# A change to a kernel

A Trainium2 kernel in raw Bass. Each change is traced through the code before it is run; then its result is given, and at the end why.

## The inputs

From the reference program:

~~~python
D_MODEL = 1024
BATCH = 1
SEQ = 512
DEPTH = 1
DEC_BATCH = 8
DEC_SEQ = 1
PAST_LEN = 2048
PAGE_SIZE = 128
PLE_DIM = 256
D_FF = 2816
EPS = 1e-6
H_GLA = 4
DK_GLA = 64
DV_GLA = 128
GLA_RANK = 16
GLA_GATE_TEMP = 16.0
GLA_CHUNK = 64
H_NSA = 8
G_NSA = 2
R_NSA = H_NSA // G_NSA
D_NSA = 64
CMP_LEN = 32
CMP_STRIDE = 16
CMP_HIDDEN = 128
SEL_BLOCK = 64
N_SELECT = 16
WINDOW = 512
Q_BLOCK = 128
FORCE_SCORE = 1e4
NEG_INF = -1e30
ATTN_SCALE = D_NSA ** -0.5
ROPE_THETA = 500000.0
ROPE_DIM = D_NSA // 4
MIX_WIDTH = H_GLA * DV_GLA + H_NSA * D_NSA
IN_SPLITS = (H_GLA * DK_GLA, H_GLA * DK_GLA, H_GLA * DV_GLA, H_GLA * DV_GLA, GLA_RANK,
             H_NSA * D_NSA, 6 * G_NSA * D_NSA, 3 * H_NSA)
IN_COLS = sum(IN_SPLITS)
kernel_name = 'hymba_gla_nsa_macaron_decoder_step'
~~~

The reference program's inputs, by name, type and shape:

~~~text
x_prompt: float32 [1, 512, 1024]
x_sample: float32 [8, 1, 1024]
cache_nsa: float32 [1, 160, 128, 4, 2, 64]
state_win: float32 [1, 8, 512, 2, 2, 64]
state_gla: float32 [1, 8, 4, 64, 128]
page_table: int32 [8, 16]
p_prompt: float32 [1, 1, 512, 256]
p_sample: float32 [1, 8, 1, 256]
ffn1_norm_pre: float32 [1, 1024]
ffn1_norm_post: float32 [1, 1024]
ffn1_w_in: float32 [1, 1024, 5632]
ffn1_w_out: float32 [1, 2816, 1024]
mix_norm_pre: float32 [1, 1024]
mix_norm_post: float32 [1, 1024]
w_mix_in: float32 [1, 1024, 2856]
w_gla_a2: float32 [1, 16, 256]
b_gla_a: float32 [1, 256]
gla_out_norm: float32 [1, 128]
cmp_pos_k: float32 [1, 32, 64]
w_cmp_k1: float32 [1, 2048, 128]
w_cmp_k2: float32 [1, 128, 64]
cmp_pos_v: float32 [1, 32, 64]
w_cmp_v1: float32 [1, 2048, 128]
w_cmp_v2: float32 [1, 128, 64]
w_mix_out: float32 [1, 1024, 1024]
ffn2_norm_pre: float32 [1, 1024]
ffn2_norm_post: float32 [1, 1024]
ffn2_w_in: float32 [1, 1024, 5632]
ffn2_w_out: float32 [1, 2816, 1024]
ple_norm_pre: float32 [1, 1024]
ple_w_gate: float32 [1, 1024, 1024]
ple_w_proj: float32 [1, 256, 1024]
ple_norm_post: float32 [1, 1024]
~~~

## The kernel

This version passes the check below. Parts that the changes do not touch are left out, as marked.

~~~python
from contextlib import ExitStack
import numpy as np
import concourse.bass as bass
from concourse import mybir
F32 = mybir.dt.float32
I32 = mybir.dt.int32
ACT = mybir.ActivationFunctionType
ALU = mybir.AluOpType
AX_X = mybir.AxisListType.X
P = 128
D_MODEL, D_FF, PLE_DIM = 1024, 2816, 256
SEQ, NB = 512, 8
T = SEQ + NB
HT = T // 2
KC = D_MODEL // P
FC = D_FF // P
GW = 256
EPS = 1e-6
H_GLA, DK, DV, RANK = 4, 64, 128, 16
H_NSA, G, R, D = 8, 2, 4, 64
PAST, PAGE = 2048, 128
# ... lines 22 to 24 left out
NCP = (SEQ - CMP_LEN) // STRIDE + 1
NCS = (PAST + 1 - CMP_LEN) // STRIDE + 1
NSB = PAST // SELB + 1
SCALE = D ** -0.5
NEG = -1e30
# ... lines 30 to 33 left out
QG, KG, VG, RG, QN, KCM, VCM, KSL, VSL, KWN, VWN = 0, 2, 4, 8, 12, 16, 17, 18, 19, 20, 21
NT = SEQ // P
# ... lines 36 to 47 left out
    rc, rs, sw = np.ones((P, T), f), np.zeros((P, T), f), np.zeros((P, P), f)
# ... lines 49 to 68 left out
    c["earlier"] = np.tile((np.arange(NSB)[None, :] < np.arange(NSB)[:, None]).astype(f).reshape(1, -1), (NB * H_NSA, 1))
# ... lines 70 to 72 left out
def build(nc, ins, outs, consts):
    ctx = ExitStack()
    with ctx:
        def sb(name, cols, dt=F32, parts=P):
            return ctx.enter_context(nc.sbuf_tensor(name, [parts, cols], dt))
        def sem(name):
            return ctx.enter_context(nc.semaphore(name))
        banks = ctx.enter_context(nc.psum_tensor("banks", [P, 8, 512], F32))
# ... lines 81 to 89 left out
        def at(o, *dims):
            n = int(np.prod(dims))
            v = arena[:, o:o + n]
            if len(dims) == 1:
                return v
            names = "abcde"[:len(dims)]
            return v.rearrange(f"p ({' '.join(names)}) -> p {' '.join(names)}",
                               **{k: d for k, d in zip(names, dims)})
        o_h, o_n, o_hid = cut(KC * T), cut(KC * T), cut(FC * T)
        o_win, o_wout = cut(2 * 2 * KC * GW), cut(2 * FC * GW)
# ... lines 100 to 102 left out
        hid = at(o_hid, FC, T)
        win = at(o_win, 4, KC, GW)
        wout = at(o_wout, 2, FC, GW)
        ident = at(cut(P), P)
        ones = at(cut(P), P)
        causal_t = at(cut(P), P)
# ... lines 109 to 114 left out
        sq2 = at(cut(2 * T), 2, T)
        ssum = at(cut(T), T)
        rs = at(cut(T), T)
        small = at(cut(64), 64)
        eps_col = small[:, 0:1]
# ... lines 120 to 129 left out
        vts = at(cut(H_GLA * DV), H_GLA * DV)[0:NB]
        ag = at(cut(T), T)
        wa2 = at(cut(256), 256)
        la = at(cut(2 * T), 2, T)
# ... lines 134 to 151 left out
        xs_ = at(o_win + 4096, 16, P)
        vtok = at(o_win + 6144, NT, H_GLA * DV)
        qr = at(o_n, R, T)
        ssel = at(o_n + R * T, PAST + 1)[0:64]
        o_b = o_wout
        gb = at(o_b, 2, SEQ)
        e1, e2 = at(o_b + 1024, 2, SEQ), at(o_b + 2048, 2, SEQ)
        kft = at(o_b + 3072, NT, 2, P)
        gs, gsd = at(o_b + 4096, 2, DV), at(o_b + 4352, 2, DV)
        att = at(o_b + 4608, H_GLA, P)
        cp = at(o_b + 5120, G, R, NCP)
        ptc = at(o_b + 5368, G, R * P)
# ... lines 164 to 171 stand in the diff
        o_m = o_hid + VWN * T
# ... lines 173 to 200 left out
        dve_step, act_step, pool_step = sem("dve_step"), sem("act_step"), sem("pool_step")
# ... lines 202 to 204 left out
        def pair(b):
            return banks[:, b:b + 2, 0:HT]
        def halves(v):
            return v.rearrange("p (a t) -> p a t", a=2)
# ... lines 209 to 259 left out
        qcur_ready, sel_scored = sem("qcur_ready"), sem("sel_scored")
# ... lines 261 to 304 left out
        kvr_made, kvr_begun = sem("kvr_made"), sem("kvr_begun")
# ... lines 306 to 516 left out
        def act_gelu(act, bank, kind, n):
            act.activation(hk[:, kind, 0:2 * n], banks[:, bank, 0:2 * n], ACT.Gelu_apprx_tanh,
                           bias=ckv[:, kind:kind + 1]).then_inc(ring_a, 1)
# ... lines 520 to 562 left out
        kwin_turned, kwt_made, win_scored = sem("kwin_turned"), sem("kwt_made"), sem("win_scored")
        rest_scored = sem("rest_scored")
        kwts = at(o_wout + 4096, 2, 512)
        def sp_window(sp):
            for b in range(NB):
                if b >= 2:
# ... lines 569 to 574 stand in the diff
                    pe.wait_ge(kwin_loaded[b % 2], 16 * (b // 2 + 1))
# ... lines 576 to 588 stand in the diff
                    mm.then_inc(win_scored, 1)
            for col, key in ((0, KWN), (1, KSL)):
                for b in range(NB):
                    pe.matmul(banks[0:64, 3, col:col + 1], at(o_qbrot, 9, 64)[:, b], hid[:, key, SEQ + b:SEQ + b + 1],
                              start=(b == 0), stop=(b == NB - 1))
# ... lines 594 to 605 stand in the diff
        new2 = small[0:64, 32:34]
# ... lines 607 to 615 stand in the diff
        imp1_ready, imp1_kept, imp_ready = sem("imp1_ready"), sem("imp1_kept"), sem("imp_ready")
        win_max, win_exp, win_probs = sem("win_max"), sem("win_exp"), sem("win_probs")
        sel_max, sel_exp, sel_probs = sem("sel_max"), sem("sel_exp"), sem("sel_probs")
        p_turned, pt_made = sem("p_turned"), sem("pt_made")
# ... lines 620 to 635 stand in the diff
            link(dve.tensor_reduce(st[:, 0:1], banks[0:64, 3, 8:8 + NCS], X, ALU.max))
            dve.tensor_scalar(st[:, 1:2], st[:, 0:1], -SCALE, None, ALU.mult).then_inc(cmp_max, 1)
            link(dve.tensor_copy(sw[:, 1:WINDOW], banks[0:64, 2, 1:WINDOW]))
            link(dve.memset(sw[:, 0:1], NEG))
# ... lines 640 to 645 stand in the diff
            dve.tensor_scalar(pcg, pcs, gates_h[:, 0:1], None, ALU.mult).then_inc(cmp_probs, 1)
            dve.wait_ge(win_exp, 1)
            link(dve.reciprocal(st[:, 7:8], st[:, 6:7]))
# ... lines 649 to 654 stand in the diff
            link(dve.tensor_tensor(imp, banks[0:64, 1, 0:NSB], forced[0:64, 0], ALU.mult))
            link(dve.tensor_tensor(imp, imp, forced[0:64, 1], ALU.add))
# ... lines 657 to 718 stand in the diff
        a_ready, att_made, o_ready, o_kept = sem("a_ready"), sem("att_made"), sem("o_ready"), sem("o_kept")
# ... lines 720 to 726 stand in the diff
                    dve.tensor_tensor_scan(gb[:, hp, x], la[:, hp, x], la[:, hp, x], 0.0, ALU.add, ALU.bypass).then_inc(dscan, 1)
            dve.wait_ge(dscan, 8)
            for hp in range(2):
                for c in range(NT):
# ... lines 731 to 778 stand in the diff
                link(dve.reciprocal(v, v))
                link(dve.scalar_tensor_tensor(out=hid[:, VG + h], in0=hid[:, VG + h], scalar=cols[:, COL_GO:COL_GO + 1],
# ... lines 781 to 808 stand in the diff
                act.activation(hid[:, RG + h], hid[:, RG + h], ACT.Silu).then_inc(gsilu, 1)
            for h in range(H_GLA):
                if h >= 2:
                    act.wait_ge(gstat, h - 1)
                act.activation(sq2[:, h % 2], hid[:, VG + h], ACT.Square).then_inc(gsq, 1)
            for h in range(H_GLA):
# ... lines 815 to 823 stand in the diff
                    for hp in range(2):
# ... lines 825 to 881 stand in the diff
            for r in range(R):
                UNITS += [("s", i, r), ("w", i, r)]
        before = lambda u, kinds: sum(x[0] in kinds for x in UNITS[:u])
        s_scored, c_read, c_sub, m_made, p_made = (sem("s_scored"), sem("c_read"), sem("c_sub"), sem("m_made"), sem("p_made"))
        c_exp, p_scaled, t_done, pt_kept, pv_done = sem("c_exp"), sem("p_scaled"), sem("t_done"), sem("pt_kept"), sem("pv_done")
# ... lines 887 to 893 stand in the diff
            if u >= 2:
# ... lines 895 to 897 left out
                else:
                    pe.wait_ge(p_made, 2 * (before(u - 2, "sw") + 1))
            for g in range(G):
                rows_ = slice(D * g, D * g + D)
                b = 2 * (u % 2) + g
                if kind == "c":
                    for r in range(R):
                        mm = pe.matmul(banks[:, b, r * NCP:(r + 1) * NCP], hid[rows_, QN + r, q], kct[rows_, NB, 0:NCP],
                                       start=True, stop=True)
                else:
                    key = hid[rows_, KSL if kind == "s" else KWN, 0:(i + 1) * P]
                    mm = pe.matmul(banks[:, b, 0:(i + 1) * P], qr[rows_, r, q], key, start=True, stop=True)
            mm.then_inc(s_scored, 1)
        def pe_turn_probs(pe, u):
# ... lines 912 to 915 left out
            for g in range(G):
                if kind == "c":
                    for r in range(R):
                        tr = pe.transpose(banks[0:NCP, 4 + g, r * P:(r + 1) * P], cp[:, g, r], ident)
                else:
                    for j in range(i + 1):
                        tr = pe.transpose(banks[:, 4 + g, j * P:(j + 1) * P], pr[:, u % 2, g, j * P:(j + 1) * P], ident)
            tr.then_inc(t_done, 1)
        def pe_values(pe, u):
# ... lines 925 to 930 left out
            for g in range(G):
# ... lines 932 to 935 left out
                for j in range(i + 1):
                    mm = pe.matmul(o, kvtok[:, j, 3 if kind == "s" else 5, D * g:D * g + D],
                                   prt[:, u % 2, g, j * P:(j + 1) * P], start=False, stop=(kind == "w" and j == i),
# ... lines 939 to 946 stand in the diff
            assert len(UNITS) == 4 + 4 * NB
# ... lines 948 to 954 left out
                    pe_values(pe, u - 1)
# ... lines 956 to 962 stand in the diff
                dve.wait_ge(s_scored, u + 1)
                if kind == "c":
                    if i:
                        dve.wait_ge(t_done, u - 2 * R)
                    add = cmp_add[:, i].unsqueeze(1).broadcast_to([P, R, NCP])
                    for g in range(G):
                        dve.tensor_tensor(cp[:, g], banks[:, b + g, 0:R * NCP].rearrange("p (r n) -> p r n", r=R), add,
                                          ALU.add).then_inc(c_read, 1)
                    dve.wait_ge(c_read, 2 * (i + 1))
                    c8 = cp.rearrange("p g r n -> p (g r) n")
                    link(dve.tensor_reduce(amx8, c8, AX_X, ALU.max))
                    dve.tensor_tensor(c8, c8, amx8.unsqueeze(2).broadcast_to([P, G * R, NCP]), ALU.subtract).then_inc(c_sub, 1)
                else:
# ... lines 976 to 979 left out
                    dve.tensor_scalar(anm[:, m], amx[:, m], -SCALE, None, ALU.mult).then_inc(m_made, 1)
# ... lines 981 to 1064 left out
        def add(pe, o, w, x, start=False, stop=False):
# ... lines 1066 to 1070 left out
        def pe_sample_values(pe, b, part):
# ... lines 1072 to 1077 left out
            mm = add(pe, o, vwbuf[s][:, part], ptw[:, part, 8 * b:8 * b + 8])
# ... lines 1079 to 1097 left out
        def pool_stores(pool):
            pool.wait_ge(kept_a, 8)
            pool.wait_ge(kept_v, 7)
            rp = outs["nsa_rows_prompt"].rearrange("l b (i p) k g d -> p (l b i) (k g d)", p=P)
            pool.dma_start(rp, kvtok[:, :, 0:4].rearrange("p i k c -> p i (k c)")).then_inc(rows_stored, 16)
            wpo = outs["win_prompt"].rearrange("l b (i p) k g d -> p (l b i) (k g d)", p=P)
            pool.dma_start(wpo, kvtok[:, :, 4:6].rearrange("p i k c -> p i (k c)")).then_inc(rows_stored, 16)
            pool.dma_start(outs["nsa_rows_sample"].rearrange("l b s k g d -> (l b s) (k g d)"),
                           kvs[:, 0:4].rearrange("p k c -> p (k c)")).then_inc(rows_stored, 16)
            ws = outs["win_sample"].rearrange("l b s k g d -> (l b) s (k g d)")
            pool.dma_start(ws[:, WINDOW - 1, :], kvs[:, 4:6].rearrange("p k c -> p (k c)")).then_inc(rows_stored, 16)
            pool.wait_ge(gates_made, 1)
            pool.dma_start(gates_h, gates_s.rearrange("b (h k) -> b h k", k=3)).then_inc(gates_moved, 16)
# ... lines 1111 to 1124 stand in the diff
        def sp_out_first(sp):
# ... lines 1126 to 1128 left out
        def sp_out_weights(sp, groups):
            wo = ins["w_mix_out"][0]
            for q in groups:
                sp.wait_ge(rest_scored, 1) if q < 2 else sp.wait_ge(pv_done, 2 * R * NT)
                c = slice(q * GW, (q + 1) * GW)
# ... lines 1134 to 1137 left out
        def sp_rest(sp):
            sp.wait_ge(rows_stored, 80)
            sp.wait_ge(so_ready, 1)
            sp.wait_ge(pv_done, 2 * R * NT)
            sp.dma_start(pstage[:, 0:4], ins["p_prompt"][0, 0].rearrange("(i p) d -> p i d", p=P)).then_inc(p_loaded, 16)
            sp.dma_start(pstage[0:NB, 4], ins["p_sample"][0].rearrange("b s d -> (b s) d")).then_inc(p_loaded, 16)
            sp.wait_ge(st_stored, 32)
            sp_ffn_out(sp, 1, ins["ffn2_w_out"][0], first=True)
            sp_ffn_in(sp, 1, ins["ffn2_w_in"][0], lambda e: e.wait_ge(y_ready, 16))
# ... lines 1147 to 1231 left out
        def pe_outputs(pe):
            pe.wait_ge(h_ready, 5 * KC)
            pe.wait_ge(rs_read, 8)
            for i in range(NT + 1):
# ... lines 1236 to 1239 left out
                for c in range(KC):
                    tr = pe.transpose(banks[0:m, 2 * (i % 2) + c // 4, c % 4 * P:(c % 4 + 1) * P], hT[:, c, i * P:i * P + m], ident)
# ... lines 1242 to 1250 left out
        def _(sp):
# ... lines 1252 to 1259 left out
            sp.dma_start(rows[COL_BA:COL_BA + 2], ins["b_gla_a"][0].rearrange("(k p) -> k p", p=P)).then_inc(rows_loaded, 16)
            for o, name in ((COL_PK, "cmp_pos_k"), (COL_PV, "cmp_pos_v")):
                sp.dma_start(rows[o:o + 16], ins[name][0].rearrange("(m t) d -> m (t d)", t=2)).then_inc(rows_loaded, 16)
            sp.dma_start(causal_t, consts["causal_t"]).then_inc(const_loaded, 16)
            sp.dma_start(causal_add, consts["causal_add"]).then_inc(const_loaded, 16)
# ... lines 1265 to 1282 left out
                    sp.dma_start(win[:, j % 4], wm[:, :, c0:c0 + GW]).then_inc(win_loaded[j % 4], 16)
# ... lines 1284 to 1290 stand in the diff
            sp_rest(sp)
        def pe_pre_stats(pe, k):
            for c in range(KC):
                pe.wait_ge(sq_ready, KC * k + c + 1)
                for a in range(2):
                    last = pe.matmul(banks[:, a, 0:HT], ones[:, :], sq[:, c, a * HT:(a + 1) * HT],
                                     start=(c == 0), stop=(c == KC - 1))
            last.then_inc(stat_ready, 1)
        def pe_post_stats(pe, k):
            pe.wait_ge(ssum_ready, k + 1)
            for a in range(2):
                last = pe.matmul(banks[:, a, 0:HT], ones[:, :], ssum[:, a * HT:(a + 1) * HT], start=True, stop=True)
# ... lines 1303 to 1340 left out
        def _(pe):
# ... lines 1342 to 1352 left out
            pe.transpose(banks[:, 6, 0:NCOL], at(o_n, P)[0:NCOL], ident[0:NCOL, 0:NCOL]).then_inc(cols_turned, 1)
# ... lines 1354 to 1375 left out
            pe_turn(pe)
# ... lines 1377 to 1384 stand in the diff
            pe_ffn(pe, 1)
# ... lines 1386 to 1392 left out
        def act_root(act, k):
            act.wait_ge(stat_ready, k + 1)
            act.activation(halves(rs), pair(0), ACT.Sqrt, bias=eps_col).then_inc(rs_read, 1)
# ... lines 1396 to 1399 left out
        def act_ffn(act, n):
            def chunk(k, c, first=False):
# ... lines 1402 to 1404 left out
                act.activation(halves(gtmp2 if c else gtmp), pair(4 * c), ACT.Silu).then_inc(silu_ready, 1)
# ... lines 1406 to 1411 left out
        def act_keep_y(act, phase):
            y0 = Y0[phase]
            for m in range(KC):
# ... lines 1415 to 1418 left out
                act.activation(halves(sq2[:, m % 2]), pair(2 * (m % 4)), ACT.Square).then_inc(y_kept, 1)
        @block.scalar
        def _(act):
            steps = [0]
            def link(ins_):
                steps[0] += 1
                ins_.then_inc(act_step, 1)
                act.wait_ge(act_step, steps[0])
                return ins_
# ... lines 1428 to 1433 left out
            for m in range(0, 2 * PROJ_G, 2):
                act.wait_ge(proj_ready, m + 1)
                act.activation(halves(hid[:, m]), pair(2 * (m % 4)), ACT.Copy).then_inc(proj_kept_a, 1)
            act_mixer_prep(act, link)
# ... lines 1438 to 1446 stand in the diff
            act_embedding(act)
# ... lines 1448 to 1455 left out
            keep_outputs(act, lambda o, i: act.activation(o, i, ACT.Copy), yo_a, 0)
        def dve_helpers(dve):
            steps = [0]
            def link(ins_):
                steps[0] += 1
                ins_.then_inc(dve_step, 1)
                dve.wait_ge(dve_step, steps[0])
# ... lines 1463 to 1482 left out
        def dve_post_norm(dve, link, k, gi, y=None):
# ... lines 1484 to 1502 left out
        def _(dve):
            link = dve_helpers(dve)
            link(dve.memset(eps_col, EPS))
            dve.memset(ones, 1.0 / D_MODEL).then_inc(init_done, 1)
            dve.wait_ge(x_turned, 1)
            link(dve.tensor_copy(hT[:, :, SEQ:T], banks[:, 7, 0:KC * NB].rearrange("p (c t) -> p c t", c=KC)))
            for c in range(KC):
                dve.wait_ge(x_turned, c + 1)
                dve.tensor_copy(hT[:, c, 0:SEQ], banks[:, c % 4, :]).then_inc(h_ready, 1)
            dve.wait_ge(cols_turned, 1)
            link(dve.tensor_copy(cols, banks[:, 6, 0:NCOL]))
            for gi in (1, 5):
                link(dve.tensor_scalar(gains[:, gi], gains[:, gi], 0.5, None, ALU.mult))
# ... lines 1516 to 1522 left out
            for m in range(1, 2 * PROJ_G, 2):
                dve.wait_ge(proj_ready, m + 1)
                dve.tensor_copy(halves(hid[:, m]), pair(2 * (m % 4))).then_inc(proj_kept_v, 1)
# ... lines 1526 to 1533 stand in the diff
            dve_post_norm(dve, link, 3, 3)
# ... lines 1535 to 1542 left out
            dve_post_norm(dve, link, 7, 7, hid)
# ... lines 1544 to 1552 left out
def kernel(**inputs):
# ... lines 1554 to 1556 left out
    arrays, ins, consts, outs = {}, {}, {}, {}
    for name, a in inputs.items():
        a = np.ascontiguousarray(a)
        arrays["in_" + name] = a
        ins[name] = nc.dram_tensor("in_" + name, a.shape, mybir.dt.from_np(a.dtype), kind="ExternalInput").ap()
    for name, a in constants().items():
        arrays["const_" + name] = a
        consts[name] = nc.dram_tensor("const_" + name, a.shape, F32, kind="ExternalInput").ap()
    for name, shape in OUTS:
        outs[name] = nc.dram_tensor(name, shape, F32, kind="ExternalOutput").ap()
# ... lines 1567 to 1569 left out
~~~

## The check

Each version is built for the chip and then run in the instruction-level simulator with its race detector on. The run must end, and the outputs must be finite and agree with the reference within bounds. A version can fail by a data race, a semaphore race, a deadlock, NaN or inf, wrong values, a read of memory that it has not written, or a refusal by the build. The simulator fills memory that was never written with NaN and refuses most reads of bytes that still belong to an earlier tile. The race detector takes semaphore waits and drains, with what follows from them, as order. Queue order serves between TensorE's matmuls and transposes, except in the row-tile case below; on another engine it does not order a compute instruction's write after an earlier compute instruction's read, whatever the distance. It also counts as data races, when nothing orders them, two engines on one PSUM bank and 32-partition quadrant, reads included; two matmuls from different row tiles of one tiling mode into one bank and quadrant; and two Pool instructions in which different Q7 cores both read or both write the same 16 partitions, the cores being counted from each operand's start partition. A wait on an engine's compute instruction covers its earlier compute instructions. Most reads of SBUF or PSUM bytes last written under another tensor's name are refused, padding included.

## Change 1, to the kernel above

~~~diff
--- before.py
+++ after.py
@@ -164,8 +164,9 @@
         cmp_ok, cmp_add = at(o_b + 6392, NT, NCP), at(o_b + 6516, NT, NCP)
         sst = at(o_b + 6640, NB, 2, DV)
         earlier = at(o_b + 8688, NSB, NSB)[0:64]
-        pick = at(o_b + 9777, NB, P)[0:NB]
         pr = at(o_win + 4096, 2, G, 512)
+        pick = at(o_win + 4096, NB, P)[0:NB]
+        qg_pair = at(o_win + 5168, 2, NB, 2)
         prt = at(o_win + 6144, 2, G, 512)
         pts = at(o_hid + KCM * T, 16, 64)
         sw = at(o_hid + VSL * T, WINDOW + 1)[0:64]
@@ -569,6 +570,8 @@
                     sp.wait_ge(kwin_turned, b - 1)
                 sp.dma_start(kwin[:, b % 2], ins["state_win"][0, b].rearrange("(w p) v g d -> p w v (g d)", p=P)[:, :, 0])\
                     .then_inc(kwin_loaded[b % 2], 16)
+                if b == 1:
+                    sp_late(sp)
         def pe_window(pe):
             for b in range(NB + 1):
                 if b < NB:
@@ -576,13 +579,18 @@
                     if b == 0:
                         pe.wait_ge(ring_a, 8 * NB + 3)
                         pe.wait_ge(ring_v, 8 * NB + 3)
-                    else:
-                        if b >= 2:
-                            pe.wait_ge(kwt_made, b - 1)
+                    elif b >= 2:
+                        pe.wait_ge(kwt_made, b - 1)
                     for w in range(NT):
                         tr = pe.transpose(banks[:, b % 2, w * P:(w + 1) * P], kwin[:, b % 2, w], ident)
                     tr.then_inc(kwin_turned, 1)
                 if b >= 1:
+                    if b == 1:
+                        pe.wait_ge(pick_loaded, 16)
+                        pe.wait_ge(sel_kept, 4)
+                    elif b >= 3:
+                        pe.wait_ge(vb_used, H_GLA * (b - 2))
+                    pe.matmul(banks[:, 4 + (b - 1) % 2, :], pick[:, b - 1], vts, start=True, stop=True).then_inc(vb_ready, 1)
                     pe.wait_ge(kwt_made, b)
                     q = at(o_qbrot, 9, 64)[:, b - 1]
                     mm = pe.matmul(banks[0:64, 2, :], q, kwts[:, (b - 1) % 2], start=(b == 1), stop=(b == NB))
@@ -594,12 +602,21 @@
             for b in range(NB):
                 mm = pe.matmul(banks[0:64, 3, 8:8 + NCS], at(o_qbraw, 9, 64)[:, b], kct[:, b], start=(b == 0), stop=(b == NB - 1))
             mm.then_inc(rest_scored, 1)
-        def act_window(act):
+        def act_window(act, link):
+            act.wait_ge(sel_scored, NB)
+            act.wait_ge(kvr_made, 4 * NB)
+            for k in range(4):
+                act.activation(ssel[:, k * 512:(k + 1) * 512], banks[0:64, 4 + k, :], ACT.Copy).then_inc(sel_kept, 1)
+            act.activation(ea.rearrange("p b h -> p h b"), la[:, :, SEQ:T], ACT.Exp, scale=1.0 / 16.0).then_inc(ea_made, 1)
             for b in range(NB):
                 act.wait_ge(kwin_turned, b + 1)
                 if b >= 2:
                     act.wait_ge(win_scored, b - 1)
                 act.activation(kwts[:, b % 2], banks[:, b % 2, :], ACT.Copy).then_inc(kwt_made, 1)
+                if b == 2:
+                    act_decay(act, link)
+        sel_kept, ea_made, pick_loaded, qg_made = sem("sel_kept"), sem("ea_made"), sem("pick_loaded"), sem("qg_made")
+        sst_scaled = sem("sst_scaled")
         gla_stored, rows_stored, st_stored = sem("gla_stored"), sem("rows_stored"), sem("st_stored")
         dscan = sem("dscan")
         st = small[0:64, 16:32]
@@ -607,9 +624,9 @@
         ptw = at(o_m, NT, 64)
         pn = at(o_m + 484, 2, NB)[0:64]
         pnt = at(o_qbraw, 2, 64)[0:NB]
-        o_dec = o_b + 10801
+        o_dec = o_win + 5120
         dec = at(o_dec, 3, 2, NT)
-        ea = at(o_dec + 24, 2, NB)
+        ea = at(o_dec + 24, NB, 2)
         gates_moved = sem("gates_moved")
         cmp_max, cmp_exp, cmp_probs, cmp_turned, pct_made = (
             sem("cmp_max"), sem("cmp_exp"), sem("cmp_probs"), sem("cmp_turned"), sem("pct_made"))
@@ -620,16 +637,16 @@
         late_loaded = sem("late_loaded")
         st_loaded = sem("st_loaded")
         def sp_late(sp):
-            sp.wait_ge(rest_scored, 1)
+            sp.wait_ge(sel_scored, NB)
+            sp.dma_start(pick, consts["pick"]).then_inc(pick_loaded, 16)
+            for hh in range(2):
+                sp.dma_start(sst[DK * hh:DK * hh + DK].rearrange("p b c e -> p (b c) e"),
+                             ins["state_gla"][0].rearrange("b (c h) d e -> h d (b c) e", h=2)[hh]).then_inc(st_loaded, 16)
             sp.dma_start(earlier, consts["earlier"].rearrange("p (a b) -> p a b", a=NSB)).then_inc(late_loaded, 16)
             sp.dma_start(cmp_ok, consts["cmp_ok"]).then_inc(late_loaded, 16)
             sp.dma_start(cmp_add, consts["cmp_add"]).then_inc(late_loaded, 16)
-            sp.dma_start(pick, consts["pick"]).then_inc(late_loaded, 16)
-            for hh in range(2):
-                sp.dma_start(sst[DK * hh:DK * hh + DK].rearrange("p b c e -> p (b c) e"),
-                             ins["state_gla"][0].rearrange("b (c h) d e -> h d (b c) e", h=2)[hh]).then_inc(st_loaded, 16)
-        def dve_softmaxes(dve, link):
-            X = AX_X
+        X = AX_X
+        def dve_maxima(dve, link):
             dve.wait_ge(rest_scored, 1)
             dve.wait_ge(gates_moved, 16)
             link(dve.tensor_copy(new2, banks[0:64, 3, 0:2]))
@@ -640,6 +657,7 @@
             link(dve.tensor_copy(sw[:, WINDOW:WINDOW + 1], new2[:, 0:1]))
             link(dve.tensor_reduce(st[:, 4:5], sw, X, ALU.max))
             dve.tensor_scalar(st[:, 5:6], st[:, 4:5], -SCALE, None, ALU.mult).then_inc(win_max, 1)
+        def dve_probs(dve, link):
             dve.wait_ge(cmp_exp, 1)
             link(dve.reciprocal(st[:, 3:4], st[:, 2:3]))
             link(dve.tensor_scalar(pcs, pcs, st[:, 3:4], None, ALU.mult))
@@ -649,6 +667,7 @@
             link(dve.tensor_tensor(st[:, 7:8], st[:, 7:8], gates_h[:, 2:3], ALU.mult))
             link(dve.tensor_scalar(sw, sw, st[:, 7:8], None, ALU.mult))
             dve.tensor_scalar(pn[:, 1], own_row[0:64], sw[:, WINDOW:WINDOW + 1], None, ALU.mult).then_inc(win_probs, 1)
+        def dve_select(dve, link):
             dve.wait_ge(imp1_ready, 1)
             dve.tensor_copy(imp1, banks[0:64, 1, 0:NSB]).then_inc(imp1_kept, 1)
             dve.wait_ge(imp_ready, 1)
@@ -657,62 +676,68 @@
             other = imp.unsqueeze(1).broadcast_to([64, NSB, NSB])
             mine = imp.unsqueeze(2).broadcast_to([64, NSB, NSB])
             link(dve.tensor_tensor(cmps[:, 1], other, mine, ALU.is_equal))
-            dve.wait_ge(late_loaded, 64)
+            dve.wait_ge(late_loaded, 48)
             link(dve.tensor_tensor(cmps[:, 1], cmps[:, 1], earlier, ALU.mult))
             link(dve.tensor_tensor(cmps[:, 0], other, mine, ALU.is_gt))
             link(dve.tensor_tensor(cmps[:, 0], cmps[:, 0], cmps[:, 1], ALU.add))
             link(dve.tensor_reduce(rank, cmps[:, 0], X, ALU.add))
             link(dve.tensor_scalar(rank, rank, N_SEL - 0.5, 1.0, ALU.is_lt, ALU.subtract))
             link(dve.tensor_scalar(rank, rank, -NEG, None, ALU.mult))
+            dve.wait_ge(sel_kept, 4)
             sv = ssel[:, 0:PAST].rearrange("p (j t s q) -> p j t s q", j=8, t=2, s=4)
-            bv = banks[0:64, 4:8, :].rearrange("p k c -> p (k c)").rearrange("p (j t s q) -> p j t s q", j=8, t=2, s=4)
             mask = rank[:, 0:NSB - 1].rearrange("p (j s) -> p j s", j=8).unsqueeze(3).broadcast_to([64, 8, 4, 32])
             for t in range(2):
-                link(dve.tensor_tensor(sv[:, :, t], bv[:, :, t], mask, ALU.add))
+                link(dve.tensor_tensor(sv[:, :, t], sv[:, :, t], mask, ALU.add))
             link(dve.tensor_copy(ssel[:, PAST:PAST + 1], new2[:, 1:2]))
             link(dve.tensor_reduce(st[:, 8:9], ssel, X, ALU.max))
             dve.tensor_scalar(st[:, 9:10], st[:, 8:9], -SCALE, None, ALU.mult).then_inc(sel_max, 1)
+        def dve_sel_probs(dve, link):
             dve.wait_ge(sel_exp, 1)
             link(dve.reciprocal(st[:, 11:12], st[:, 10:11]))
             link(dve.tensor_tensor(st[:, 11:12], st[:, 11:12], gates_h[:, 1:2], ALU.mult))
             link(dve.tensor_scalar(ssel, ssel, st[:, 11:12], None, ALU.mult))
             dve.tensor_scalar(pn[:, 0], own_row[0:64], ssel[:, PAST:PAST + 1], None, ALU.mult).then_inc(sel_probs, 1)
-        def act_softmaxes(act):
+        def act_exps(act):
             act.wait_ge(cmp_max, 1)
             act.activation(pcs, banks[0:64, 3, 8:8 + NCS], ACT.Exp, bias=st[:, 1:2], scale=SCALE,
                            accum_out=st[:, 2:3]).then_inc(cmp_exp, 1)
             act.wait_ge(win_max, 1)
             act.activation(sw, sw, ACT.Exp, bias=st[:, 5:6], scale=SCALE, accum_out=st[:, 6:7]).then_inc(win_exp, 1)
+        def act_keep_cmp(act):
             act.wait_ge(cmp_turned, 1)
             act.activation(at(o_m + 256, P)[0:NCS], banks[0:NCS, 0, 0:P], ACT.Copy).then_inc(pct_made, 1)
+        def act_sel_exp(act):
             act.wait_ge(sel_max, 1)
             act.activation(ssel, ssel, ACT.Exp, bias=st[:, 9:10], scale=SCALE, accum_out=st[:, 10:11]).then_inc(sel_exp, 1)
+        def act_keep_probs(act):
             for k, (o, i) in enumerate((
-                    (pts[:, 0:8].rearrange("p a c -> p (a c)"), banks[:, 4, :]),
-                    (pts[:, 8:16].rearrange("p a c -> p (a c)"), banks[:, 5, :]),
-                    (ptw.rearrange("p a c -> p (a c)"), banks[:, 6, 0:256]),
-                    (pnt.rearrange("p a c -> p (a c)"), banks[0:NB, 7, 0:P]))):
-                act.wait_ge(p_turned, k + 1)
+                    (pts[:, 0:8].rearrange("p a c -> p (a c)"), banks[:, 1, :]),
+                    (pts[:, 8:16].rearrange("p a c -> p (a c)"), banks[:, 4, :]),
+                    (ptw.rearrange("p a c -> p (a c)"), banks[:, 5, 0:256]),
+                    (pnt.rearrange("p a c -> p (a c)"), banks[0:NB, 5, 256:256 + P]))):
+                act.wait_ge(p_turned, min(k, 2) + 1)
                 act.activation(o, i, ACT.Copy).then_inc(pt_made, 1)
-        def pe_softmaxes(pe):
+        def pe_turn_cmp(pe):
             pe.wait_ge(cmp_probs, 1)
             pe.transpose(banks[0:NCS, 0, 0:64], pcs, ident[0:64, 0:64])
             pe.transpose(banks[0:NCS, 0, 64:128], pcg, ident[0:64, 0:64]).then_inc(cmp_turned, 1)
+        def pe_importance(pe):
             pe.wait_ge(pct_made, 1)
             pe.matmul(banks[0:64, 1, 0:NSB], pct[0:NCS], overlap[0:NCS], start=True, stop=True).then_inc(imp1_ready, 1)
             pe.wait_ge(imp1_kept, 1)
             pe.matmul(banks[0:64, 1, 0:NSB], group_sum[0:64], imp1, start=True, stop=True).then_inc(imp_ready, 1)
+        def pe_turn_sample_probs(pe):
             pe.wait_ge(sel_probs, 1)
             pe.wait_ge(win_probs, 1)
             for j in range(16):
-                tr = pe.transpose(banks[:, 4 + j // 8, j % 8 * 64:(j % 8 + 1) * 64], ssel[:, j * P:(j + 1) * P], ident[0:64, 0:64])
+                tr = pe.transpose(banks[:, 4 if j // 8 else 1, j % 8 * 64:(j % 8 + 1) * 64], ssel[:, j * P:(j + 1) * P],
+                                  ident[0:64, 0:64])
                 if j % 8 == 7:
                     tr.then_inc(p_turned, 1)
             for w in range(NT):
-                tr = pe.transpose(banks[:, 6, w * 64:(w + 1) * 64], sw[:, w * P:(w + 1) * P], ident[0:64, 0:64])
-            tr.then_inc(p_turned, 1)
+                pe.transpose(banks[:, 5, w * 64:(w + 1) * 64], sw[:, w * P:(w + 1) * P], ident[0:64, 0:64])
             for k in range(2):
-                tr = pe.transpose(banks[0:NB, 7, k * 64:(k + 1) * 64], pn[:, k], ident[0:64, 0:64])
+                tr = pe.transpose(banks[0:NB, 5, 256 + k * 64:256 + (k + 1) * 64], pn[:, k], ident[0:64, 0:64])
             tr.then_inc(p_turned, 1)
         b_ready, e_ready, qk_ready = sem("b_ready"), sem("e_ready"), sem("qk_ready")
         kf_turned, kf_made = sem("kf_turned"), sem("kf_made")
@@ -720,7 +745,7 @@
         kv_ready, kv_used, gs_ready, gs_done = sem("kv_ready"), sem("kv_used"), sem("gs_ready"), sem("gs_done")
         vb_ready, vb_used, os_ready, os_kept = sem("vb_ready"), sem("vb_used"), sem("os_ready"), sem("os_kept")
         gsq, gstat, groot, gsilu, mix_g = sem("gsq"), sem("gstat"), sem("groot"), sem("gsilu"), sem("mix_g")
-        def dve_gla(dve, link):
+        def dve_decay(dve, link):
             for hp in range(2):
                 for c in range(NT):
                     x = slice(c * P, (c + 1) * P)
@@ -731,48 +756,50 @@
                     x = slice(c * P, (c + 1) * P)
                     dve.tensor_scalar(e1[:, hp, x], gb[:, hp, x], gb[:, hp, c * P + 63:c * P + 64], None,
                                       ALU.subtract).then_inc(b_ready, 1)
+        def dve_decayed(dve, link):
             dve.wait_ge(e_ready, 1)
             link(dve.tensor_copy(dec[:, 2], e1.rearrange("p h (c t) -> p h c t", c=NT)[:, :, :, P - 1]))
             dve.scalar_tensor_tensor(out=e1, in0=hid[:, QG:QG + 2, 0:SEQ], scalar=DK ** -0.5, in1=e1,
                                      op0=ALU.mult, op1=ALU.mult).then_inc(qk_ready, 1)
             dve.tensor_tensor(e2, hid[:, KG:KG + 2, 0:SEQ], e2, ALU.mult).then_inc(qk_ready, 1)
-            for c in range(NT):
-                dve.wait_ge(o_ready, 2 * c)
-                for hh in range(2):
-                    dve.wait_ge(a_ready, 2 * c + hh + 1)
-                    dve.scalar_tensor_tensor(out=att.rearrange("p (c h) t -> p h c t", h=2)[:, hh],
-                                             in0=banks[:, 2 + hh, 0:256].rearrange("p (c t) -> p c t", c=2), scalar=-NEG,
-                                             in1=causal_t.unsqueeze(1).broadcast_to([P, 2, P]),
-                                             op0=ALU.min, op1=ALU.mult).then_inc(att_made, 1)
-                dve.wait_ge(kv_ready, c + 1)
-                for hp in range(2):
-                    kv = banks[:, 6, hp * P:(hp + 1) * P]
-                    if c == 0:
-                        link(dve.tensor_scalar(gs[:, hp], kv, dec[:, 2, hp, c:c + 1], None, ALU.mult))
-                    else:
-                        link(dve.tensor_scalar(gs[:, hp], gs[:, hp], dec[:, 1, hp, c:c + 1], None, ALU.mult))
-                        link(dve.scalar_tensor_tensor(out=gs[:, hp], in0=kv, scalar=dec[:, 2, hp, c:c + 1], in1=gs[:, hp],
-                                                      op0=ALU.mult, op1=ALU.add))
-                dve.sem_inc(kv_used, 1)
-                if c < NT - 1:
-                    dve.wait_ge(o_ready, 2 * c + 2)
-                    for hp in range(2):
-                        dve.tensor_scalar(gsd[:, hp], gs[:, hp], dec[:, 0, hp, c + 1:c + 2], None, ALU.mult).then_inc(gs_ready, 1)
-                else:
-                    dve.sem_inc(gs_done, 1)
-            dve.wait_ge(st_loaded, 32)
+        def dve_sample_states(dve, link):
             for b in range(NB):
-                for hp in range(2):
-                    dve.tensor_scalar(sst[:, b, hp], sst[:, b, hp], ea[:, hp, b:b + 1], None, ALU.mult).then_inc(dscan, 1)
-            dve.wait_ge(dscan, 8 + 2 * NB)
-            for b in range(NB):
+                if b == 0:
+                    dve.wait_ge(sst_scaled, 1)
                 dve.wait_ge(vb_ready, b + 1)
                 for h in range(H_GLA):
                     hp, x = h // 2, slice(DK * (h % 2), DK * (h % 2) + DK)
-                    up = dve.scalar_tensor_tensor(out=sst[x, b, hp], in0=banks[x, b % 2, h * DV:(h + 1) * DV],
-                                                  scalar=hid[x, KG + hp, SEQ + b:SEQ + b + 1], in1=sst[x, b, hp],
-                                                  op0=ALU.mult, op1=ALU.add)
-                    up.then_inc(vb_used, 1)
+                    dve.scalar_tensor_tensor(out=sst[x, b, hp], in0=banks[x, 4 + b % 2, h * DV:(h + 1) * DV],
+                                             scalar=hid[x, KG + hp, SEQ + b:SEQ + b + 1], in1=sst[x, b, hp],
+                                             op0=ALU.mult, op1=ALU.add).then_inc(vb_used, 1)
+                if b == 3:
+                    dve_decayed(dve, link)
+        def dve_gla_chunk(dve, link, c):
+            dve.wait_ge(o_ready, 2 * c) if c else None
+            for hh in range(2):
+                dve.wait_ge(a_ready, 2 * c + hh + 1)
+                dve.scalar_tensor_tensor(out=att.rearrange("p (c h) t -> p h c t", h=2)[:, hh],
+                                         in0=banks[:, 4 + hh, 0:256].rearrange("p (c t) -> p c t", c=2), scalar=-NEG,
+                                         in1=causal_t.unsqueeze(1).broadcast_to([P, 2, P]),
+                                         op0=ALU.min, op1=ALU.mult).then_inc(att_made, 1)
+            dve.wait_ge(kv_ready, c + 1)
+            for hp in range(2):
+                kv = banks[:, 2, hp * P:(hp + 1) * P]
+                if c == 0:
+                    link(dve.tensor_scalar(gs[:, hp], kv, dec[:, 2, hp, c:c + 1], None, ALU.mult))
+                else:
+                    link(dve.tensor_scalar(gs[:, hp], gs[:, hp], dec[:, 1, hp, c:c + 1], None, ALU.mult))
+                    link(dve.scalar_tensor_tensor(out=gs[:, hp], in0=kv, scalar=dec[:, 2, hp, c:c + 1], in1=gs[:, hp],
+                                                  op0=ALU.mult, op1=ALU.add))
+            dve.sem_inc(kv_used, 1)
+            if c < NT - 1:
+                if c:
+                    dve.wait_ge(o_ready, 2 * c + 2)
+                for hp in range(2):
+                    dve.tensor_scalar(gsd[:, hp], gs[:, hp], dec[:, 0, hp, c + 1:c + 2], None, ALU.mult).then_inc(gs_ready, 1)
+            else:
+                dve.sem_inc(gs_done, 1)
+        def dve_gla_norm(dve, link):
             for h in range(H_GLA):
                 v = ssum if h % 2 else rs
                 dve.wait_ge(groot, h + 1)
@@ -781,28 +808,30 @@
                                               in1=v, op0=ALU.mult, op1=ALU.mult))
                 dve.wait_ge(gsilu, h + 1)
                 dve.tensor_tensor(hid[:, RG + h], hid[:, RG + h], hid[:, VG + h], ALU.mult).then_inc(mix_g, 1)
-        def act_gla(act, link):
+        def act_decay(act, link):
             T16 = 1.0 / 16.0
             act.wait_ge(b_ready, 8)
             g4 = gb.rearrange("p h (c t) -> p h c t", c=NT)
             act.activation(dec[:, 0], g4[:, :, :, 63], ACT.Exp, scale=T16)
             act.activation(dec[:, 1], g4[:, :, :, P - 1], ACT.Exp, scale=T16)
-            act.activation(ea, la[:, :, SEQ:T], ACT.Exp, scale=T16)
             link(act.activation(e2, e1, ACT.Exp, scale=-T16))
             act.activation(e1, e1, ACT.Exp, scale=T16).then_inc(e_ready, 1)
+        def act_keep_keys(act):
             for k in range(2):
                 act.wait_ge(kf_turned, k + 1)
                 act.activation(kft[:, 2 * k:2 * k + 2].rearrange("p c h d -> p (c h d)"), banks[:, k, :], ACT.Copy).then_inc(kf_made, 1)
-            for c in range(NT):
-                for hh in range(2):
-                    act.wait_ge(o_ready, 2 * c + hh + 1)
-                    act.activation(hid[:, VG + hh:VG + hh + 3:2, c * P:(c + 1) * P],
-                                   banks[:, 4 + hh, 0:256].rearrange("p (c t) -> p c t", c=2), ACT.Copy).then_inc(o_kept, 1)
+        def act_gla_chunk(act, c):
+            for hh in range(2):
+                act.wait_ge(o_ready, 2 * c + hh + 1)
+                act.activation(hid[:, VG + hh:VG + hh + 3:2, c * P:(c + 1) * P],
+                               banks[:, 6 + hh, 0:256].rearrange("p (c t) -> p c t", c=2), ACT.Copy).then_inc(o_kept, 1)
+        def act_sample_out(act):
             act.wait_ge(os_ready, 1)
             for hh in range(2):
                 act.activation(hid[:, VG + hh:VG + hh + 3:2, SEQ:T],
-                               banks[:, 2 + hh, 0:2 * NB].rearrange("p (c b) -> p c b", c=2), ACT.Copy,
+                               banks[:, 3, 0:4 * NB].rearrange("p (c b h) -> p c b h", c=2, h=2)[:, :, :, hh], ACT.Copy,
                                scale=DK ** -0.5).then_inc(os_kept, 1)
+        def act_gla_norm(act):
             act.wait_ge(os_kept, 2)
             act.wait_ge(o_kept, 8)
             for h in range(H_GLA):
@@ -815,9 +844,9 @@
                 if h >= 2:
                     act.wait_ge(mix_g, h - 1)
                 act.wait_ge(gstat, h + 1)
-                act.activation(halves(ssum if h % 2 else rs), pair(4 + 2 * (h % 2)), ACT.Sqrt, bias=eps_col,
+                act.activation(halves(ssum if h % 2 else rs), pair(2 if h % 2 else 6), ACT.Sqrt, bias=eps_col,
                                scale=float(D_MODEL // DV)).then_inc(groot, 1)
-        def pe_gla(pe):
+        def pe_gla_keys(pe):
             pe.wait_ge(qk_ready, 2)
             for k in range(2):
                 for c in range(2):
@@ -825,57 +854,100 @@
                         x = (2 * k + c) * P
                         tr = pe.transpose(banks[:, k, (2 * c + hp) * P:(2 * c + hp + 1) * P], e2[:, hp, x:x + P], ident)
                 tr.then_inc(kf_turned, 1)
-            pe.wait_ge(kf_made, 2)
-            pe.wait_ge(pt_made, 4)
-            for c in range(NT):
-                x = slice(c * P, (c + 1) * P)
+        def pe_gla_scores(pe, c):
+            x = slice(c * P, (c + 1) * P)
+            if c == 0:
+                pe.wait_ge(vb_used, H_GLA * NB)
+            else:
                 pe.wait_ge(att_made, 2 * c)
-                for hh in range(2):
-                    r_ = slice(DK * hh, DK * hh + DK)
-                    for hp in range(2):
-                        mm = pe.matmul(banks[:, 2 + hh, hp * P:(hp + 1) * P], e2[r_, hp, x], e1[r_, hp, x], start=True, stop=True)
-                    mm.then_inc(a_ready, 1)
-                pe.wait_ge(kv_used, c)
-                for hh in range(2):
-                    for hp in range(2):
-                        h = 2 * hp + hh
-                        mm = pe.matmul(banks[DK * hh:DK * hh + DK, 6, hp * P:(hp + 1) * P],
-                                       kft[:, c, hp, DK * hh:DK * hh + DK], vtok[:, c, h * DV:(h + 1) * DV],
-                                       start=True, stop=True)
-                mm.then_inc(kv_ready, 1)
-                pe.wait_ge(o_kept, 2 * c)
-                pe.wait_ge(gs_ready, 2 * c)
-                for hh in range(2):
-                    pe.wait_ge(att_made, 2 * c + hh + 1)
-                    r_ = slice(DK * hh, DK * hh + DK)
-                    for hp in range(2):
-                        h = 2 * hp + hh
-                        o = banks[:, 4 + hh, hp * P:(hp + 1) * P]
-                        mm = pe.matmul(o, vtok[:, c, h * DV:(h + 1) * DV], att[:, h], start=True, stop=(c == 0))
-                        if c > 0:
-                            mm = pe.matmul(o, gsd[r_, hp], e1[r_, hp, x], start=False, stop=True)
-                    mm.then_inc(o_ready, 1)
-            pe.wait_ge(late_loaded, 64)
-            for b in range(NB):
-                if b >= 2:
-                    pe.wait_ge(vb_used, H_GLA * (b - 1))
-                pe.matmul(banks[:, b % 2, :], pick[:, b], vts, start=True, stop=True).then_inc(vb_ready, 1)
-            pe.wait_ge(vb_used, H_GLA * NB)
             for hh in range(2):
                 r_ = slice(DK * hh, DK * hh + DK)
                 for hp in range(2):
-                    for b in range(NB):
-                        mm = pe.matmul(banks[:, 2 + hh, hp * NB + b:hp * NB + b + 1], sst[r_, b, hp],
-                                       hid[r_, QG + hp, SEQ + b:SEQ + b + 1], start=True, stop=True)
+                    mm = pe.matmul(banks[:, 4 + hh, hp * P:(hp + 1) * P], e2[r_, hp, x], e1[r_, hp, x], start=True, stop=True)
+                mm.then_inc(a_ready, 1)
+            if c == 0:
+                pe.wait_ge(kf_made, 2)
+                pe.wait_ge(win_max, 1)
+            else:
+                pe.wait_ge(kv_used, c)
+            for hh in range(2):
+                for hp in range(2):
+                    h = 2 * hp + hh
+                    mm = pe.matmul(banks[DK * hh:DK * hh + DK, 2, hp * P:(hp + 1) * P],
+                                   kft[:, c, hp, DK * hh:DK * hh + DK], vtok[:, c, h * DV:(h + 1) * DV],
+                                   start=True, stop=True)
+            mm.then_inc(kv_ready, 1)
+        def pe_gla_out(pe, c):
+            x = slice(c * P, (c + 1) * P)
+            if c == 0:
+                pe.wait_ge(sel_kept, 4)
+            else:
+                pe.wait_ge(o_kept, 2 * c)
+                pe.wait_ge(gs_ready, 2 * c)
+            for hh in range(2):
+                pe.wait_ge(att_made, 2 * c + hh + 1)
+                r_ = slice(DK * hh, DK * hh + DK)
+                for hp in range(2):
+                    h = 2 * hp + hh
+                    o = banks[:, 6 + hh, hp * P:(hp + 1) * P]
+                    mm = pe.matmul(o, vtok[:, c, h * DV:(h + 1) * DV], att[:, h], start=True, stop=(c == 0))
+                    if c > 0:
+                        mm = pe.matmul(o, gsd[r_, hp], e1[r_, hp, x], start=False, stop=True)
+                mm.then_inc(o_ready, 1)
+        def pe_sample_gla(pe):
+            pe.wait_ge(qg_made, 2)
+            for hp in range(2):
+                for b in range(NB):
+                    o = 2 * (hp * NB + b)
+                    mm = pe.matmul(banks[:, 3, o:o + 2], sst[:, b, hp], qg_pair[:, hp, b], start=True, stop=True)
             mm.then_inc(os_ready, 1)
+        def pe_gla_norm(pe):
             pe.wait_ge(o_kept, 8)
+            pe.wait_ge(os_kept, 2)
+            pe.wait_ge(kv_used, NT)
             for h in range(H_GLA):
                 pe.wait_ge(gsq, h + 1)
                 if h >= 2:
                     pe.wait_ge(groot, h - 1)
                 for a in range(2):
-                    mm = pe.matmul(banks[:, 4 + 2 * (h % 2) + a, 0:HT], ones, sq2[:, h % 2, a * HT:(a + 1) * HT], start=True, stop=True)
+                    mm = pe.matmul(banks[:, (2 if h % 2 else 6) + a, 0:HT], ones, sq2[:, h % 2, a * HT:(a + 1) * HT], start=True, stop=True)
                 mm.then_inc(gstat, 1)
+        def pe_gla_and_softmaxes(pe):
+            pe_gla_keys(pe)
+            pe_gla_scores(pe, 0)
+            pe_gla_out(pe, 0)
+            pe_gla_scores(pe, 1)
+            pe_turn_cmp(pe)
+            pe_gla_out(pe, 1)
+            pe_importance(pe)
+            pe_sample_gla(pe)
+            for c in (2, 3):
+                pe_gla_scores(pe, c)
+                pe_gla_out(pe, c)
+            pe_turn_sample_probs(pe)
+            pe_gla_norm(pe)
+        def dve_gla_and_softmaxes(dve, link):
+            dve_maxima(dve, link)
+            dve_gla_chunk(dve, link, 0)
+            dve_probs(dve, link)
+            dve_gla_chunk(dve, link, 1)
+            dve_select(dve, link)
+            dve_gla_chunk(dve, link, 2)
+            dve_gla_chunk(dve, link, 3)
+            dve_sel_probs(dve, link)
+            dve_gla_norm(dve, link)
+        def act_gla_and_softmaxes(act):
+            act_keep_keys(act)
+            act_exps(act)
+            act_gla_chunk(act, 0)
+            act_keep_cmp(act)
+            act_gla_chunk(act, 1)
+            act_sample_out(act)
+            act_sel_exp(act)
+            act_gla_chunk(act, 2)
+            act_gla_chunk(act, 3)
+            act_keep_probs(act)
+            act_gla_norm(act)
         UNITS = []
         for i in range(NT):
             UNITS.append(("c", i, 0))
@@ -887,7 +959,7 @@
         ao_kept = sem("ao_kept")
         amx, anm = small[:, 34:38], small[:, 38:42]
         asu, acf = small[:, 42:46], small[:, 46:50]
-        amx8, acf8 = small[:, 50:58], at(o_dec + 40, 8)
+        amx8, acf8 = small[:, 50:58], at(o_b + 10801, 8)
         def pe_scores(pe, u):
             kind, i, r = UNITS[u]
             q = slice(i * P, (i + 1) * P)
@@ -939,8 +1011,8 @@
                                    skip_group_check=True)
             mm.then_inc(pv_done, 1)
         def pe_attention(pe):
-            pe.wait_ge(os_kept, 2)
             pe.wait_ge(groot, 4)
+            pe.wait_ge(pt_made, 4)
             pe_scores(pe, 0)
             pe_scores(pe, 1)
             pe_sample_start(pe)
@@ -956,7 +1028,7 @@
             pe_values(pe, len(UNITS) - 1)
             pe_sample_end(pe)
         def dve_attention(dve, link):
-            dve.wait_ge(late_loaded, 64)
+            dve.wait_ge(late_loaded, 48)
             def maxima(u):
                 kind, i, r = UNITS[u]
                 b = 2 * (u % 2)
@@ -1111,14 +1183,26 @@
             pool.dma_start(ws[:, 0:WINDOW - 1, :], ins["state_win"].rearrange("l b s k g d -> (l b) s (k g d)")[:, 1:WINDOW, :])\
                 .then_inc(rows_stored, 16)
             pool_cache(pool)
+            pool.wait_ge(sel_scored, NB)
+            pool.memset(qg_pair, 0.0).then_inc(pool_step, 1)
+            pool.wait_ge(pool_step, 1)
+            for hh in range(2):
+                x = slice(DK * hh, DK * hh + DK)
+                pool.tensor_copy(qg_pair[x, :, :, hh], hid[x, QG:QG + 2, SEQ:T]).then_inc(qg_made, 1)
+                pool.wait_ge(qg_made, hh + 1)
+            pool.wait_ge(st_loaded, 32)
+            pool.wait_ge(ea_made, 1)
+            pool.tensor_tensor(sst.rearrange("p b h e -> p (b h) e"), sst.rearrange("p b h e -> p (b h) e"),
+                               ea.rearrange("p b h -> p (b h)").unsqueeze(2).broadcast_to([P, 2 * NB, DV]), ALU.mult)\
+                .then_inc(sst_scaled, 1)
+            pool.wait_ge(vb_used, H_GLA * NB)
+            for hh in range(2):
+                pool.dma_start(outs["gla_sample"][0].rearrange("b (c h) d e -> h d (b c) e", h=2)[hh],
+                               sst[DK * hh:DK * hh + DK].rearrange("p b c e -> p (b c) e")).then_inc(st_stored, 16)
             pool.wait_ge(gs_done, 1)
             for hh in range(2):
                 pool.dma_start(outs["gla_prompt"].rearrange("l b (c h) d e -> h d (l b c) e", h=2)[hh],
                                gs[DK * hh:DK * hh + DK]).then_inc(gla_stored, 16)
-            pool.wait_ge(vb_used, H_GLA * NB)
-            for hh in range(2):
-                pool.dma_start(outs["gla_sample"][0].rearrange("b (c h) d e -> h d (b c) e", h=2)[hh],
-                               sst[DK * hh:DK * hh + DK].rearrange("p b c e -> p (b c) e")).then_inc(st_stored, 16)
             pool.wait_ge(rows_stored, 80)
             pool.wait_ge(gla_stored, 32)
             pool.wait_ge(st_stored, 32)
@@ -1284,7 +1368,6 @@
             sp_mixer_small(sp)
             sp_cache(sp)
             sp_window(sp)
-            sp_late(sp)
             sp_out_first(sp)
             sp_values(sp)
             sp_out_last(sp)
@@ -1377,8 +1460,7 @@
             pe_position(pe)
             pe_cache(pe)
             pe_window(pe)
-            pe_softmaxes(pe)
-            pe_gla(pe)
+            pe_gla_and_softmaxes(pe)
             pe_attention(pe)
             pe_out(pe)
             pe_pre_stats(pe, 2)
@@ -1438,9 +1520,8 @@
             keep_turned(act, lambda o, i: act.activation(o, i, ACT.Copy), kept_a, 0)
             act_gates(act)
             act_cache(act, link)
-            act_window(act)
-            act_softmaxes(act)
-            act_gla(act, link)
+            act_window(act, link)
+            act_gla_and_softmaxes(act)
             act_attention(act)
             act_keep_y(act, "out")
             act_root(act, 3)
@@ -1526,8 +1607,9 @@
             dve_mixer_prep(dve, link)
             keep_turned(dve, dve.tensor_copy, kept_v, 1)
             dve_cache(dve, link)
-            dve_softmaxes(dve, link)
-            dve_gla(dve, link)
+            dve_decay(dve, link)
+            dve_sample_states(dve, link)
+            dve_gla_and_softmaxes(dve, link)
             dve_attention(dve, link)
             dve_sample_out(dve)
             dve_sum_squares(dve, "out", 1)
~~~

### Trace

1. Hunks in order.
- Layout: `pick` moves from o_b+9777 to o_win+4096, new `qg_pair` at o_win+5168.
- `sp_window`: `sp_late` is called at b == 1. `pe_window`: `pick` matmuls into banks 4/5, waits `pick_loaded`, `sel_kept`, `vb_used`.
- `act_window`: banks 4-7 are copied to `ssel`, `ea` is made, `act_decay` runs after b == 2. New semaphores.
- `o_dec` moves to o_win+5120, `ea` becomes (NB, 2). `sp_late` waits `sel_scored`, and `late_loaded` totals 48.
- Softmax functions are split. The probability transposes use banks 1, 4, 5.
- GLA is split. Scores use banks 4/5, kv bank 2, outputs 6/7, sample output 3, norm 6/7 and 2/3.
- `acf8` sits at o_b+10801, and attention waits `groot` and `pt_made`. Pool builds `qg_pair`, scales `sst`, and stores `sst` earlier. Callers are reordered.

2. Space in the window area. `pick` is 8*128 = 1024 columns, 4096..5120. `dec` is 24, 5120..5144; `ea` is 16, to 5160; `qg_pair` is 32, 5168..5200. They are disjoint. `vtok` starts at 6144. `pr` covers 4096..6144 but is written only in attention, after PE, DVE and Pool have read these. `sp_out_weights` loads q < 2 after `rest_scored` and later groups after `pv_done`. Its destination is left out; two `win` slots of 2048 columns would end at 4096. `xs_` also covers 4096..6144; its last reader is in omitted cache code. The new writers `pick`, `ea` and `qg_pair` all wait `sel_scored` NB, and `dec` follows on ACT.

3. Does the early GLA collide with `kwts`, o_b+4096..5120? `gs`, `gsd` and `att` are in exactly that range. Their first writes are in `dve_gla_chunk(0)`, after `dve_maxima` waits `rest_scored`, which PE raises after the last window matmul. `gb` and `e1`, o_b+0..2048, are written right after `dve_cache`, with no new wait. What the cache keeps there, and where `kwin` lies, is left out. This remains unproven.

4. Window loop. SP loads kwin 0 and 1, then waits `sel_scored`, which PE raises before the window. PE b=1 waits `pick_loaded` 16 and `sel_kept` 4. ACT raises `sel_kept` before any `kwin_turned` wait, so no cycle. The bank 4 matmul comes after ACT has read banks 4-7. At b=3 the wait is `vb_used` 4: bank 4's b=0 readers are done. At b=8 it is 24, so sample 5 is finished and bank 5 is free for sample 7. `vts` readiness follows from `ring_v`, `ring_a` and `sel_kept`, provided its writer sits before those, in omitted lines.

5. Can DVE and ACT block each other here? DVE sample 0 waits `sst_scaled`; Pool needs `st_loaded` 32 (`sp_late`) and `ea_made` (before the ACT loop). After b=3 DVE waits `e_ready`, given by ACT after its b=2 trip, which needs `kwin_turned` 3, `win_scored` 1 and `b_ready` 8. `dve_decay` gave the 8 earlier. PE trip 3 needs only `vb_used` 4 from DVE. The chain advances to `vb_used` 32.

6. Pool. The memset of `qg_pair` is followed by `pool.wait_ge(pool_step, 1)`, then two copies with waits on `qg_made`. Is `pool_step` still zero? It was declared already, and no printed line uses it, but the omitted `pool_cache` could. A previous increment would leave the memset unordered with the copies. The printed lines do not decide it. The multiply is SBUF fp32 with `ea` broadcast, legal on GpSimd; (b h) is contiguous in the new `ea`. ACT writes it through "p b h -> p h b" from [P, 2, NB], so shapes match. DVE updates wait `sst_scaled`, and the store waits `vb_used` 32.

7. Sample output values. `sst[:, b, hp]` is K=128, M=128; the moving operand is [128, 2], zero in the other head's half. Column 2*(hp*8+b)+hh matches "(c b h)" and VG+hh with step 2. The last column is 31. Every byte of `qg_pair` is set by the memset.

8. Bank 3 under `pe_sample_gla`: the ACT exp and DVE reads there precede `cmp_probs`, which PE waited in `pe_turn_cmp`. Bank 0 for `pe_turn_cmp`: ACT finished the kft copy (`kf_made` 2 in scores 0). Bank 1 for importance: same wait. Bank 2 for kv: `win_max` 1 follows DVE's copy of bank 2, and later chunks wait `kv_used`. Banks 6/7: `sel_kept` 4 first, then `o_kept`. Scores 0 wait `vb_used` 32 before reusing 4/5.

9. Chunk chain by hand. c=0: a_ready 2, att_made 2, kv_used 1, gs_ready 2. The first `gsd` write skips the `o_ready` wait; no earlier reader exists. c=1: PE scores need att_made 2 and kv_used 1, then `pe_turn_cmp` waits `cmp_probs`, made by `dve_probs` before DVE chunk 1. PE out 1 needs o_kept 2, which ACT gives before `act_keep_cmp`. DVE then sees o_ready 4 and proceeds to select. PE importance waits `pct_made` (ACT already freed by cmp_turned) and `imp1_kept`. c=2: DVE waits o_ready 4 and a_ready 5; PE reaches it after `qg_made`. ACT waits `sel_max` before chunk 2; select gives it without chunk 2. c=3: att_made 6, kv_used 3, o_kept 6, gs_ready 6 all arrive. No cycle.

10. Probability transposes. Bank 1 was read as imp before `sel_probs`; banks 4/5 were read by DVE chunk 3 before it. `p_turned` is raised three times, and ACT waits 1, 2, 3, 3. Bank 5 holds 256 + 128 columns, within 512. Both consumers of bank 5 wait for the final increment.

11. Norm and attention. PE waits o_kept 8, os_kept 2, kv_used 4, and `pair(6)`/`pair(2)` match banks 6-7 and 2-3. Attention waits groot 4 and pt_made 4, covering banks 0-7. `late_loaded` has three DMAs, so 48 is exact in both waits.

12. Selection. ACT's copies fill `ssel` columns 0..2047; `sel_kept` 4 precedes the in-place mask add, and column 2048 comes from `new2`. `ssel` ends at 2080+2049 = 4129 of 4160. Only one SBUF pair starts at partition 0, which meets the quadrant rule for two-input Vector instructions in the Trainium skill.

13. Weighing. No printed line shows a cycle, bank conflict or value error. The open risks are the early `gb`/`e1` writes over wout bytes, the old use of `pool_step`, and `sp_values` waits left out; each would show as a data race. The riskiest new access in print is the `pick` matmul into banks 4/5, closed by `pe.wait_ge(sel_kept, 4)`. The forecast is a pass, with a race as the alternative.

Verdict before the run: it passes the check (chance of passing: 66 in 100).

### Result

The version passed the check.

## Why change 1 passed

A near version failed with a data race:

~~~text
RaceCondition: Serialization hazard (Pool instruction with Q7 core 0 reading SBUF partitions 64-79 then Pool instruction with Q7 core 4 reading SBUF partitions 64-79): the earlier instruction is Pool instruction #85 and engine Pool is only synchronized with Pool instructions through #83 when the current instruction issues; two Q7 cores both reading, or both writing, the same 16 SBUF partitions at the same time can corrupt data and hang the Pool engine (seen on trn2 hardware). Make the Pool engine wait for the earlier instruction's completion before it issues the current one.
Earlier instruction:
[cut]
~~~

From that version to this one:

~~~diff
--- before.py
+++ after.py
@@ -896,5 +896,5 @@
                 mm.then_inc(o_ready, 1)
         def pe_sample_gla(pe):
-            pe.wait_ge(qg_made, 1)
+            pe.wait_ge(qg_made, 2)
             for hp in range(2):
                 for b in range(NB):
@@ -1189,6 +1189,6 @@
             for hh in range(2):
                 x = slice(DK * hh, DK * hh + DK)
-                cp_ = pool.tensor_copy(qg_pair[x, :, :, hh], hid[x, QG:QG + 2, SEQ:T])
-            cp_.then_inc(qg_made, 1)
+                pool.tensor_copy(qg_pair[x, :, :, hh], hid[x, QG:QG + 2, SEQ:T]).then_inc(qg_made, 1)
+                pool.wait_ge(qg_made, hh + 1)
             pool.wait_ge(st_loaded, 32)
             pool.wait_ge(ea_made, 1)
@@ -1369,5 +1369,4 @@
             sp_cache(sp)
             sp_window(sp)
-            sp_late(sp)
             sp_out_first(sp)
             sp_values(sp)
~~~

The easiest place to break was the short Pool sequence before the `sst` multiply. Per the check's text, Q7 cores are counted from each operand's start partition. `qg_pair[x, :, :, hh]` and its `hid` source at hh = 1 start at partition 64, so core 0 serves 64-79. The `tensor_tensor` on `sst` starts at partition 0, so core 4 reads 64-79.

Here each copy carries `.then_inc(qg_made, 1)` and is followed by `pool.wait_ge(qg_made, hh + 1)`. Pool waits for 2 before the multiply, and `pe.wait_ge(qg_made, 2)` matches the two increments.

The near version had only `cp_.then_inc(qg_made, 1)` after the loop and no Pool wait. Its later waits, `st_loaded` and `ea_made`, come from a DMA and from ACT, so they cover no copy. The diff also drops a second call of `sp_late(sp)`, which the message does not concern. The message fits: core 0 then core 4, both reading 64-79, earlier instruction #85, Pool synchronized only through #83. The second copy is likely #85 and the multiply the current instruction; the memset, waited through `pool_step`, is likely #83. The rule that decides comes from the message and the check's text: two different cores reading the same 16 partitions must be separated by a wait or an explicit drain. The message reports this hazard as seen on trn2 hardware.

The trace in hindsight. The forecast was right, but no step named the closest risk. Step 6 reached the Pool lines and noted "two copies with waits on `qg_made`", yet judged the multiply only by legality, layout and order against DVE and the store, and never mapped cores for the start-64 copy against the start-0 multiply.

Step 12 is false in "Only one SBUF pair starts at partition 0": `dve_select` alone has several, among them `imp` with `forced`, `cmps` with `earlier`, and `sv` with `mask`. `forced`, `earlier` and `ssel` are sliced from partition 0; the lines that place `imp`, `cmps` and `rank` are left out.

Step 2 is also inexact in "`dec` follows on ACT": `dec[:, 2]` is written by DVE in `dve_decayed`, after `e_ready`.

Steps 2, 3, 4, 6 and 13 left points on omitted lines: `xs_` readers, early `gb`/`e1` writes, the `vts` writer, earlier use of `pool_step`, the waits of `sp_values`. The pass settles these for the simulator's checker; no chip run is shown.

To carry over. When Pool compute instructions are added with operands that start at different partitions, map the Q7 cores from each operand's start and check for a Pool wait on the earlier one's completion wherever two different cores read, or write, the same 16 partitions.
